# A change to a kernel

A Trainium2 kernel in Tile for eight cores. Each change is traced through the code before it is run; then its result is given, and at the end why.

## The inputs

From the reference program:

~~~python
D_MODEL = 1024
BATCH = 1
SEQ = 2048
DEPTH = 1
PLE_DIM = 256
RWKV_HEADS = 8
RWKV_HEAD_DIM = 64
RWKV_WIDTH = RWKV_HEADS * RWKV_HEAD_DIM
DECAY_LORA = 64
AAA_LORA = 64
MV_LORA = 32
GATE_LORA = 128
LNX_EPS = 64e-5
SWA_Q_HEADS = 8
SWA_KV_HEADS = 2
SWA_HEAD_DIM = 64
SWA_GROUP = SWA_Q_HEADS // SWA_KV_HEADS
SWA_WIDTH = SWA_Q_HEADS * SWA_HEAD_DIM
SWA_KV_WIDTH = SWA_KV_HEADS * SWA_HEAD_DIM
WINDOW = 128
BLOCK = 128
ATTN_SCALE = 1.0 / math.sqrt(SWA_HEAD_DIM)
REL_BUCKETS = 32
REL_MAX_DIST = 128
MIX_WIDTH = RWKV_WIDTH + SWA_WIDTH
D_FF = 4 * D_MODEL
NORM_EPS = 1e-6
RWKV_COLS = 3 * RWKV_WIDTH + DECAY_LORA + AAA_LORA + GATE_LORA
SWA_COLS = SWA_WIDTH + 2 * SWA_KV_WIDTH
IN_COLS = RWKV_COLS + SWA_COLS
kernel_name = "hymba_rwkv7_swa_sink_hybrid"
_drawn_inputs = setup_float32
def setup_float32(seed: int = 0) -> dict:
    key = jax.random.key(0)
    ks = iter(jax.random.split(key, 40))
    f32 = jnp.float32
    def nrm(shape, scale):
        return jax.random.normal(next(ks), shape, f32) * scale
    def gain(shape):
        return 1.0 + nrm(shape, 0.05)
    L, Lm1 = DEPTH, DEPTH - 1
    return {
        "x": nrm((BATCH, SEQ, D_MODEL), 1.0),
        "p": nrm((DEPTH, BATCH, SEQ, PLE_DIM), 1.0),
        "norm_mix_g": gain((L, D_MODEL)),
        "w_in": nrm((L, D_MODEL, IN_COLS), D_MODEL ** -0.5),
        "mu_shift": jax.random.uniform(next(ks), (L, RWKV_COLS), f32),
        "w0": jax.random.uniform(next(ks), (L, RWKV_WIDTH), f32, -5.0, 0.0),
        "w_up": nrm((L, DECAY_LORA, RWKV_WIDTH), 0.1),
        "a0": nrm((L, RWKV_WIDTH), 0.1),
        "a_up": nrm((L, AAA_LORA, RWKV_WIDTH), 0.5 * AAA_LORA ** -0.5),
        "g_up": nrm((L, GATE_LORA, RWKV_WIDTH), GATE_LORA ** -0.5),
        "vres_down": nrm((Lm1, D_MODEL, MV_LORA), D_MODEL ** -0.5),
        "mu_vres": jax.random.uniform(next(ks), (Lm1, MV_LORA), f32),
        "v0": 1.0 + nrm((Lm1, RWKV_WIDTH), 0.1),
        "vres_up": nrm((Lm1, MV_LORA, RWKV_WIDTH), 0.5 * MV_LORA ** -0.5),
        "k_k": 0.85 + nrm((L, RWKV_WIDTH), 0.05),
        "k_a": 1.0 + nrm((L, RWKV_WIDTH), 0.05),
        "r_k": nrm((L, RWKV_HEADS, RWKV_HEAD_DIM), 0.1),
        "lnx_g": gain((L, RWKV_WIDTH)),
        "lnx_b": nrm((L, RWKV_WIDTH), 0.01),
        "sinks": nrm((L, SWA_Q_HEADS), 1.0),
        "rel_bias": nrm((REL_BUCKETS, SWA_Q_HEADS), 0.5),
        "w_out": nrm((L, MIX_WIDTH, D_MODEL), MIX_WIDTH ** -0.5),
        "norm_mlp_g": gain((L, D_MODEL)),
        "w_ff_up": nrm((L, D_MODEL, D_FF), D_MODEL ** -0.5),
        "w_ff_down": nrm((L, D_FF, D_MODEL), D_FF ** -0.5),
        "ple_proj": nrm((L, PLE_DIM, D_MODEL), PLE_DIM ** -0.5),
        "ple_norm_g": gain((L, D_MODEL)),
        "ple_gate": nrm((L, D_MODEL, D_MODEL), D_MODEL ** -0.5),
        "final_norm_g": gain((D_MODEL,)),
    }
def setup_float32(seed=0):
    import zlib
    import numpy as np
    out = dict(_drawn_inputs(seed))
    spreads = {}
    factors = {'w_up': 3.183,
     'a0': 3.799,
     'k_k': 14.715,
     'k_a': 2.73,
     'lnx_g': 3.455,
     'lnx_b': 30.276,
     'sinks': 8.0,
     'ple_norm_g': 3.36,
     'rel_bias': 3.228}
    for name, (base, spread) in spreads.items():
        noise = np.random.default_rng([zlib.crc32(name.encode()), seed]).standard_normal(out[name].shape)
        drawn = base * np.exp(spread * noise) if base else spread * noise
        out[name] = __import__('jax').numpy.asarray(drawn.astype(out[name].dtype))
    for name, factor in factors.items():
        out[name] = (out[name] * factor).astype(out[name].dtype)
    return out
def setup_inputs():
    return {k: jnp.asarray(v).astype(jnp.bfloat16) for k, v in setup_float32(0).items()}
~~~

## The kernel

This version passes the check below. Parts that the changes do not touch are left out, as marked.

~~~python
import math
from contextlib import ExitStack
import ml_dtypes
import numpy as np
import concourse.bass as bass
from concourse import mybir
from concourse.libnrt import PhysicalAddress, get_dma_mask_from_physical, logical_to_physical_core_id
F32 = mybir.dt.float32
BF = mybir.dt.bfloat16
ACT = mybir.ActivationFunctionType
OP = mybir.AluOpType
AX = mybir.AxisListType
# ... lines 13 to 54 left out
def kernel(tc, ins, outs):
# ... lines 56 to 62 left out
    V, S, G, PE = nc.vector, nc.scalar, nc.gpsimd, nc.tensor
    def dbg(name, ap):
        if DBG is not None:
            d = nc.dram_tensor("dbg_" + name, list(ap.shape), ap.dtype, kind="Internal")
            nc.sync.dma_start(out=d[tuple(slice(None) for _ in ap.shape)], in_=ap)
            DBG.append("dbg_" + name)
    with (
        tc.sbuf_pool(name="keep", bufs=1) as kp,
# ... lines 71 to 73 left out
    ):
# ... lines 75 to 81 left out
        rp = rwx.enter_context(tc.sbuf_pool(name="rw", bufs=1))
# ... lines 83 to 87 left out
        xin = kp.tile([128, 2, 1024], BF, name="xin")
        W = rp.tile([128, 2, 4, 4, 128], BF, name="W")
        BK = rp.tile([128, 4, 4, 2, 64], BF, name="BK")
        AR = rp.tile([128, 4, 4, 2, 64], BF, name="AR")
        xh = W[:, 0, 0:2].rearrange("p a c t -> p (a c t)")
        xd = ins["x"][0]
        cb = kp.tile([128, 1280], BF, name="cb")
        ident, center, ones = cb[:, 0:128], cb[:, 128:256], cb[:, 256:384]
        mmk, ndk, adk, aok, scanm, flip = cb[:, 384:512], cb[:, 512:640], cb[:, 640:768], cb[:, 768:896], cb[:, 896:1152], cb[:, 1152:1280]
        flag = kp.tile([128, 10], F32, name="flag")
        pr = kp.tile([58, 128], BF, name="pr")
# ... lines 99 to 104 left out
        def row(eng, nm):
            src = ins[nm][0]
# ... lines 107 to 112 left out
        wcol = {}
        win_d = ins["w_in"][0].rearrange("(k p) c -> p k c", p=128)
        def load_win(gi):
            c = order[gi]
            t = wtiles[gi // 2][:, :, (gi % 2) * 256 : (gi % 2) * 256 + 256]
            nc.sync.dma_start(out=t, in_=win_d[:, :, c : c + 256])
            for half in range(2):
                wcol[c + 128 * half] = t[:, :, half * 128 : half * 128 + 128]
        lw = rp.tile([128, 2, 512], BF, name="lw")
        V.memset(lw[:], 0.0)
        gup = rp.tile([128, 512], BF, name="gup")
        hot = rp.tile([33, 768], BF, name="hot")
        rb = rp.tile([33, 8], BF, name="rb")
        snk = rp.tile([128, 8], BF, name="snk")
# ... lines 127 to 133 stand in the diff
        nc.sync.dma_start(out=xh, in_=xd[bass.ds((pid * 256 + 1920) % 2048, 128), :])
        S.dma_start(out=cb[:], in_=big_d[:, :])
        row(S, "norm_mix_g")
        row(S, "mu_shift")
        row(S, "w0")
        nc.sync.dma_start(out=flag[:], in_=flag_d[bass.ds(pid, 1), :].to_broadcast([128, 10]))
        row(G, "a0")
        row(G, "k_k")
        row(G, "k_a")
        row(G, "r_k")
        load_win(0)
        load_win(1)
        row(nc.sync, "lnx_g")
        row(nc.sync, "lnx_b")
        row(nc.sync, "norm_mlp_g")
        load_win(2)
        nc.sync.dma_start(out=lw[0:64, 0], in_=ins["w_up"][0])
        nc.sync.dma_start(out=lw[64:128, 1], in_=ins["a_up"][0])
        nc.sync.dma_start(out=gup[:], in_=ins["g_up"][0])
# ... lines 153 to 156 left out
        nc.sync.dma_start(out=rb[0:32, :], in_=ins["rel_bias"][:, :])
        nc.sync.dma_start(out=snk[:], in_=ins["sinks"][0:1, :].to_broadcast([128, 8]))
        nc.sync.dma_start(out=pin[:], in_=ins["p"][0, 0][bass.ds(pid * 256, 256), :].rearrange("(t p) f -> p t f", p=128))
        nc.sync.dma_start(out=wple[:], in_=ins["ple_proj"][0].rearrange("(k p) f -> p k f", p=128))
        nc.sync.dma_start(out=gple[:], in_=ins["ple_norm_g"][0:1, :].to_broadcast([128, 1024]))
        nc.sync.dma_start(out=gfin[:], in_=ins["final_norm_g"][:].unsqueeze(0).to_broadcast([128, 1024]))
# ... lines 163 to 166 left out
        wout_d = ins["w_out"][0].rearrange("(k p) f -> p k f", p=128)
        wup_d = ins["w_ff_up"][0].rearrange("(k p) f -> p k f", p=128)
        wdn_d = ins["w_ff_down"][0].rearrange("(k p) f -> p k f", p=128)
        wg_d = ins["ple_gate"][0].rearrange("(k p) f -> p k f", p=128)
        wout = [stream(wp, "w8k", wout_d, False, i, 5) for i in range(2)]
        wup = [stream(wp, "w8k", wup_d, False, i, 5) for i in range(3)]
        prm = kp.tile([128, 58], F32, name="prm")
        pb = bank("prb", BF, tag="sol")
        PE.transpose(pb[:, 0:58], pr[:], ident[0:58, 0:58])
        V.tensor_copy(out=prm[:], in_=pb[:, 0:58])
        nhalf = kp.tile([128, 8], F32, name="nhalf")
        V.memset(nhalf[:], -0.5)
        I32 = mybir.dt.int32
        def rstd(out, in_, eps, scale=1.0):
            n = out.free_size() if hasattr(out, "free_size") else int(np.prod(out.shape[1:]))
            nw = kp.tile([128, 3, 16], F32, name="nw", bufs=3)
# ... lines 183 to 186 left out
            for it in range(NEWTON):
                V.scalar_tensor_tensor(out=t, in0=y, scalar=-0.5, in1=y, op0=OP.mult, op1=OP.mult)
                V.tensor_mul(out=t, in0=t, in1=x)
                if it == NEWTON - 1 and scale != 1.0:
                    V.tensor_scalar(out=t, in0=t, scalar1=1.5, scalar2=scale, op0=OP.add, op1=OP.mult)
# ... lines 192 to 194 left out
        epsc = kp.tile([128, 2], F32, name="epsc")
        V.memset(epsc[:, 0:1], 64e-5)
        V.memset(epsc[:, 1:2], 1e-6)
        def rstda(out, in_, bias):
            S.activation(out=out, in_=in_, func=ACT.Ln, bias=bias)
            S.activation(out=out, in_=out, func=ACT.Exp, scale=-0.5)
# ... lines 201 to 205 left out
        prx = kp.tile([128, 40], F32, name="prx")
        o1 = off["mu_shift"]
        V.tensor_scalar(out=prx[:, 0:14], in0=prm[:, o1 : o1 + 14], scalar1=-1.0, scalar2=1.0, op0=OP.mult, op1=OP.add)
        o1 = off["w0"]
        V.tensor_scalar(out=prx[:, 14:22], in0=prm[:, o1 : o1 + 8], scalar1=0.5, scalar2=None, op0=OP.mult)
        o1 = off["k_a"]
        V.tensor_scalar(out=prx[:, 22:26], in0=prm[:, o1 : o1 + 4], scalar1=0.5, scalar2=None, op0=OP.mult)
        V.tensor_scalar(out=prx[:, 26:30], in0=prm[:, o1 : o1 + 4], scalar1=-0.5, scalar2=1.0, op0=OP.mult, op1=OP.add)
        rkm = rp.tile([128, 4, 128], BF, name="rkm")
        for j in range(4):
            V.tensor_scalar(out=rkm[:, j], in0=ones, scalar1=par("r_k", j), scalar2=None, op0=OP.mult)
        if True:
            ss = kp.tile([128, 3], F32, name="ss")
            rs = kp.tile([128, 3], F32, name="rs")
# ... lines 220 to 222 left out
            for t in (1, 2, 0):
# ... lines 224 to 226 left out
                else:
                    S.activation(out=junk, in_=xs[t], func=ACT.Square, scale=1.0 / 32.0, accum_out=ss[:, t : t + 1])
# ... lines 229 to 233 left out
            hT = rp.tile([128, 8, 384], BF, name="hT")
            for k in range(8):
                b = bank("hTb", tag=("sol", "swa")[k % 2])
                for t in (1, 2, 0):
                    PE.matmul(b[:, t * 128 : t * 128 + 128], lhsT=xs[t][:, k * 128 : k * 128 + 128], rhs=dg[:, t], start=True, stop=True, skip_group_check=True)
# ... lines 239 to 242 left out
            def proj(blk, out):
# ... lines 244 to 249 left out
                V.scalar_tensor_tensor(out=out, in0=b[:, 1:257], scalar=prx[:, blk : blk + 1], in1=m[:], op0=OP.mult, op1=OP.add)
            xwa = rp.tile([128, 256], BF, name="xwa")
            xg = rp.tile([128, 256], BF, name="xg")
            proj(12, xwa[:])
            S.activation(out=xwa[0:64, :], in_=xwa[0:64, :], func=ACT.Tanh)
            proj(13, xg[:])
            S.activation(out=xg[:], in_=xg[:], func=ACT.Tanh, scale=0.5)
            V.tensor_scalar(out=xg[:], in0=xg[:], scalar1=0.5, scalar2=0.5, op0=OP.mult, op1=OP.add)
            vT = rp.tile([128, 4, 256], BF, name="vT")
            Pend = rp.tile([128, 4, 4], F32, name="Pend")
            E = rp.tile([128, 4, 256], BF, name="E")
            Fb = rp.tile([128, 4, 256], BF, name="Fb")
            GT = rp.tile([128, 4, 4, 64], BF, name="GT")
            BKT = rp.tile([128, 4, 4, 128], BF, name="BKT")
            UV = rp.tile([128, 2, 4, 4, 64], BF, name="UV")
            Rf = rp.tile([128, 4, 4, 64], BF, name="Rf")
            idp = rp.tile([128, 4, 4, 64], BF, name="idp")
            Rg = rp.tile([128, 4, 256], BF, name="Rg")
            Z = rp.tile([128, 5, 4, 128], BF, name="Z")
            XK = rp.tile([128, 4, 4, 128], BF, name="XK")
            zero = rp.tile([128, 512], BF, name="zero")
            V.memset(zero[:], 0.0)
            V.memset(UV[:], 0.0)
            V.memset(Z[:, 0], 0.0)
            id4 = ident.unsqueeze(1).to_broadcast([128, 4, 128])
            idr = rp.tile([128, 4, 64], BF, name="idr")
            for h in range(2):
                q = slice(h * 64, h * 64 + 64)
                G.tensor_copy(out=idr[q], in_=ident[q, q].unsqueeze(1).to_broadcast([64, 4, 64]))
                G.tensor_copy(out=Z[q, 0, :, 64:128], in_=idr[q])
# ... lines 280 to 289 left out
            def m4(out, lhsT, rhs, start=True, stop=True):
                for c in range(4):
                    PE.matmul(out[:, c * 128 : c * 128 + 128], lhsT=lhsT[:, c], rhs=rhs[:, c], start=start, stop=stop, skip_group_check=True)
# ... lines 293 to 295 left out
            def evict(out, in_):
# ... lines 297 to 299 left out
                else:
                    S.copy(out=out, in_=in_)
            tags = dict(AD="t1", A4="t1", ET="t1", N2="t3", X0="t3", X3="t3", A2="t4", X1="t4", AO="t6", X2="t6")
# ... lines 303 to 307 left out
            def step(j, name, lhsT, rhs, add=None, out=None):
# ... lines 309 to 316 left out
                else:
                    if add is not None:
                        PE.matmul(b[:], lhsT=ident, rhs=add.rearrange("p j t -> p (j t)"), start=True, stop=False, skip_group_check=True)
                    m4(b, lhsT, rhs, start=add is None)
                    S.copy(out=t, in_=v4(b))
                return t
            def cstep(j, name, lhsT, rhs, add=None, block=None):
                b = bank(name + "_b", tag=("sol", "prep")[j % 2])
                fold = add is not None and j % 2 == 1
                if fold:
                    PE.matmul(b[:, 0:256], lhsT=ident, rhs=add.rearrange("p j t -> p (j t)"), start=True, stop=False, skip_group_check=True)
                for c in range(4):
                    PE.matmul(b[:, c * 64 : c * 64 + 64], lhsT=lhsT[:, c], rhs=rhs[:, c], start=not fold, stop=True, skip_group_check=True)
                b4 = b[:, 0:256].rearrange("p (j t) -> p j t", j=4)
                t = None if block is not None else sp.tile([128, 4, 64], BF, name=name, tag="c" + name, bufs=4)[:]
                for q in half if block is not None else [slice(0, 128)]:
                    dst = block[q, :, q] if block is not None else t
                    if j % 2:
                        S.copy(out=dst, in_=b4[q])
# ... lines 336 to 340 left out
            half = [slice(0, 64), slice(64, 128)]
            def prep_a(j):
                def tt(name, dt=BF):
                    return sp.tile([128, 256], dt, name=name, bufs=2)
                rT, kT, taT, Pc, Pi, kn, k2, tmp, tmp2 = (tt(n) for n in ("rT", "kT", "taT", "Pc", "Pi", "kn", "k2", "tmp", "tmp2"))
                sq = k2
                th, L = tt("th", F32), tt("L", F32)
                Pp = PPt[j % 2]
                proj(j, rT[:])
                proj(4 + j, kT[:])
                proj(8 + j, vT[:, j])
                bw = bank("lw_b")
                PE.matmul(bw[:, 0:256], lhsT=lw[:, 0, j * 128 : j * 128 + 128], rhs=xwa[:], start=True, stop=True)
# ... lines 354 to 360 stand in the diff
                S.activation(out=Pc[:], in_=L[:], func=ACT.Exp)
                S.activation(out=Pi[:], in_=L[:], func=ACT.Exp, scale=-1.0)
                S.activation(out=ch(Pp[:])[:, :, 1:64], in_=ch(L[:])[:, :, 0:63], func=ACT.Exp)
                S.activation(out=Pend[:, j], in_=ch(L[:])[:, :, 63], func=ACT.Exp)
                S.activation(out=sq[:], in_=kT[:], func=ACT.Square, scale=par("k_k", j))
                bs = bank("ss_b")
                rf = sp.tile([128, 4], F32, name="rnf", bufs=2)
                rnb = sp.tile([128, 4], BF, name="rnb", bufs=2)
                for tb in range(2):
                    PE.matmul(bs[:, tb * 2 : tb * 2 + 2], lhsT=sq[:, tb * 128 : tb * 128 + 128], rhs=ones[:, 0:128:64], start=True, stop=True, skip_group_check=True)
                V.tensor_scalar(out=rf[:], in0=bs[:, 0:4], scalar1=1e-24, scalar2=None, op0=OP.max)
                G.tensor_tensor(out=rnb[:], in0=rf[:], in1=nhalf[:, 0:4], op=OP.pow)
                rn2 = sp.tile([128, 4, 64], BF, name="rn2", bufs=2)
                G.tensor_copy(out=rn2[:], in_=rnb[:].unsqueeze(2).to_broadcast([128, 4, 64]))
                S.activation(out=tmp[:], in_=taT[:], func=ACT.Identity, scale=prx[:, 22 + j : 23 + j], bias=prx[:, 26 + j : 27 + j])
                V.tensor_scalar(out=tmp2[:], in0=taT[:], scalar1=-0.5, scalar2=-0.5, op0=OP.mult, op1=OP.add)
                return rT, kT, Pc, Pi, kn, k2, tmp, tmp2, rn2, Pp
            def prep_b(j, st):
# ... lines 379 to 381 left out
                for tb in range(2):
                    PE.matmul(bn[:, tb * 128 : tb * 128 + 128], lhsT=rn2[:, tb * 2 : tb * 2 + 2].rearrange("p a t -> p (a t)"), rhs=ident, start=True, stop=True, skip_group_check=True)
# ... lines 384 to 388 left out
                for h in range(2):
                    q = half[h]
# ... lines 391 to 400 left out
            def front(j):
                ND, AB = NDt[j], ABt[j]
                bm = [bank("mm_b", tag="sol") for h in range(2)]
                for c in range(4):
                    for h in range(2):
                        q = half[h]
# ... lines 407 to 410 left out
                ba = [bank("a_b", tag="sol") for h in range(2)]
                for c in range(4):
                    for h in range(2):
                        q = half[h]
                        PE.matmul(ba[h][q, c * 64 : c * 64 + 64], lhsT=AR[q, j, c, 0, :], rhs=BK[q, j, c, h, :], start=True, stop=True)
                D1 = sp.tile([128, 4, 64], BF, name="D1", bufs=4)
                for h in range(2):
                    q = half[h]
# ... lines 419 to 421 left out
                    S.copy(out=AB[q, :, q], in_=ba[h][q, 0:256].rearrange("p (j t) -> p j t", j=4))
                bv = bank("v_b", tag="sol")
                for c in range(4):
                    for h in range(2):
                        PE.matmul(bv[half[1 - h], c * 64 : c * 64 + 64], lhsT=vT[:, j, c * 64 : c * 64 + 64], rhs=center[:, half[h]], start=True, stop=True, skip_group_check=True)
                for h in range(2):
                    q = half[1 - h]
                    S.copy(out=UV[q, h, j], in_=bv[q, 0:256].rearrange("p (j t) -> p j t", j=4))
# ... lines 430 to 432 left out
                S.copy(out=BKT[:, j], in_=bt[:, 0:512].rearrange("p (j t) -> p j t", j=4))
# ... lines 434 to 437 left out
            def x0(j, m):
                bx = bank("x0_b", tag=("sol", "prep")[j % 2])
                for c in range(4):
                    for h in range(2):
                        q = half[h]
                        PE.matmul(bx[q, c * 128 : c * 128 + 64], lhsT=AR[:, j, c, 0, :], rhs=ident[:, q], start=True, stop=True, skip_group_check=True)
                        PE.matmul(bx[q, c * 128 + 64 : c * 128 + 128], lhsT=W[:, h, j, c, 0:64], rhs=UV[:, h, j, c, :], start=True, stop=True, skip_group_check=True)
                m["X0"] = sol("X0")[:]
                (S.copy if j % 2 else V.tensor_copy)(out=m["X0"], in_=v4(bx))
# ... lines 447 to 452 left out
            def back(j):
                for h in range(2):
                    q = half[h]
# ... lines 456 to 458 left out
                for h in range(2):
                    q = half[h]
                    PE.matmul(bg[h][q, 0:256], lhsT=ident[q, q], rhs=idp[q, j].rearrange("p j t -> p (j t)"), start=True, stop=False, skip_group_check=True)
                for c in range(4):
                    for h in range(2):
                        q = half[h]
                        PE.matmul(bg[h][q, c * 64 : c * 64 + 64], lhsT=XK[q, j, c, 0:64], rhs=BKT[q, j, c, q], start=False, stop=True, skip_group_check=True)
                for h in range(2):
                    q = half[h]
                    PE.matmul(br[h][q, 0:256], lhsT=ident[q, q], rhs=AR[q, j, :, 1, :], start=True, stop=False, skip_group_check=True)
                for c in range(4):
                    for h in range(2):
                        q = half[h]
                        last = PE.matmul(br[h][q, c * 64 : c * 64 + 64], lhsT=XK[q, j, c, 0:64], rhs=W[q, h, j, c, 64:128], start=False, stop=True, skip_group_check=True)
                for h in range(2):
                    q = half[h]
                    evict(GT[q, j], bg[h][q, 0:256].rearrange("p (j t) -> p j t", j=4))
                    evict(Rf[q, j], br[h][q, 0:256].rearrange("p (j t) -> p j t", j=4))
                return last
            wv8 = rp.tile([8, 768], BF, name="wv8")
            for i in range(2):
                b = bank("rel_b", tag="swa")
                PE.matmul(b[0:8, 0:384], lhsT=rb[:], rhs=hot[:, i * 384 : i * 384 + 384], start=True, stop=True)
                V.tensor_copy(out=wv8[:, i * 384 : i * 384 + 384], in_=b[0:8, 0:384])
            G.dma_start(out=wd[:, :], in_=wv8[:])
            biasN = rp.tile([128, 8, 256], BF, name="biasN")
            biasT = rp.tile([128, 2, 8, 128], BF, name="biasT")
            G.dma_start(out=biasN[:], in_=bass.AP(wd, 384, [[1, 128], [768, 8], [1, 256]]))
            for kb in range(2):
                G.dma_start(out=biasT[:, kb], in_=bass.AP(wd, 129 - 128 * kb, [[1, 128], [768, 8], [1, 128]]))
            biasP = rp.tile([128, 8, 128], BF, name="biasP")
# ... lines 490 to 495 stand in the diff
                    st[j] = prep_a(j)
                elif job[0] == "B":
# ... lines 498 to 503 stand in the diff
                    if nm == "X0":
                        x0(j, m)
                    elif nm == "X4":
                        step(j, nm, m[lt], m[rh], add=m[add], out=XK[:, j])
                    elif nm in ("D2", "D3", "Yd", "D4"):
                        m[nm] = cstep(j, nm, m[lt], m[rh], add=m[add] if add else None, block=D4t[j] if nm == "D4" else None)
                    else:
                        m[nm] = step(j, nm, m[lt], m[rh], add=m[add] if add else None)
            for j in range(4):
                last = back(j)
            qT = rp.tile([128, 4, 256], BF, name="qT")
            for j in range(4):
                b = bank("q_b", tag="swa")
# ... lines 517 to 520 left out
            kTT = rp.tile([128, 2, 384], BF, name="kTT")
# ... lines 522 to 525 left out
            S.copy(out=kTT[:, 0], in_=b[:, 0:384])
            for h in range(2):
                G.dma_start(out=kTT[half[h], 1], in_=kTT[half[1 - h], 0])
            va = rp.tile([128, 3, 2, 66], BF, name="va")
# ... lines 530 to 534 left out
            S.copy(out=va[:, :, :, 0:64], in_=b[:, 0:384].rearrange("p (t g d) -> p t g d", t=3, g=2))
# ... lines 536 to 540 left out
            nmx = rp.tile([128, 2, 2, 4], BF, name="nmx")
            nsk = rp.tile([128, 2, 4], BF, name="nsk")
            esk = rp.tile([128, 2, 2, 4], F32, name="esk")
            swT = kp.tile([128, 4, 256], BF, name="swT")
# ... lines 545 to 547 left out
            def local_states():
                for c2 in range(2):
                    b = bank("lz_b", tag="sol")
                    for i in range(2):
                        for j in range(4):
                            for h in range(2):
                                q = half[h]
                                col = i * 256 + j * 64
                                PE.matmul(b[q, col : col + 64], lhsT=BKT[:, j, c2 * 2 + i, q], rhs=UV[:, h, j, c2 * 2 + i, :], start=True, stop=True, skip_group_check=True)
                    evict(LZ[:, c2 * 2 : c2 * 2 + 2], b[:].rearrange("p (c j t) -> p c j t", c=2, j=4))
            def chain(c):
                bz = [bank("z_b", tag="sol") for h in range(2)]
                for j in range(4):
                    for h in range(2):
                        q = half[h]
                        if c < 3:
                            PE.matmul(bz[h][q, j * 128 : j * 128 + 128], lhsT=GT[q, j, c, :], rhs=Z[q, c, j, :], start=(j == 0), stop=False, skip_group_check=True)
                        else:
                            PE.matmul(bz[h][q, j * 128 : j * 128 + 64], lhsT=GT[q, j, c, :], rhs=Z[q, c, j, 0:64], start=(j == 0), stop=False, skip_group_check=True)
                            PE.matmul(bz[h][q, j * 128 + 64 : j * 128 + 128], lhsT=Z[q, c, j, 64:128], rhs=GT[q, j, c, :], start=False, stop=False, skip_group_check=True)
                for h in range(2):
                    q = half[h]
                    PE.matmul(bz[h][q, :].rearrange("p (j t) -> p j t", j=4)[:, :, 0:64], lhsT=ident[q, q], rhs=LZ[q, c], start=False, stop=True, skip_group_check=True)
                for h in range(2):
                    q = half[h]
                    dst = snd[q] if c == 3 else Z[q, c + 1]
                    last = (V.tensor_copy if c == 3 and h == 0 else S.copy)(out=dst, in_=bz[h][q, :].rearrange("p (j t) -> p j t", j=4))
                return last
            def logits(tb, jj):
                bs = [bank("lg_b", tag=("swa", "prep")[jj]) for h in range(2)]
                for h in range(2):
                    hs = slice(h + 4 * jj, h + 4 * jj + 3, 2)
                    b3 = bs[h][:].rearrange("p (j t) -> p j t", j=2)
                    if tb == 0:
                        PE.matmul(b3[:, :, 0:128], lhsT=flip, rhs=biasP[:, hs, :], start=True, stop=False, skip_group_check=True)
                        PE.matmul(b3[:, :, 128:256], lhsT=flip, rhs=biasN[:, hs, 128:256], start=False, stop=False, skip_group_check=True)
                    else:
                        PE.matmul(bs[h][:], lhsT=flip, rhs=biasN[:, hs, :], start=True, stop=False, skip_group_check=True)
                for i in range(2):
                    for h in range(2):
                        q = half[h]
                        j = jj * 2 + i
                        PE.matmul(bs[h][:, i * 256 : i * 256 + 256], lhsT=qT[q, j, tb * 128 : tb * 128 + 128], rhs=kTT[q, (j // 2) ^ h, tb * 128 : tb * 128 + 256], start=False, stop=True, skip_group_check=True)
                for h in range(2):
                    V.tensor_reduce(out=nmx[:, tb, h, jj * 2 : jj * 2 + 2], in_=bs[h][:].rearrange("p (j t) -> p j t", j=2), axis=AX.X, op=OP.max, negate=True)
                if jj == 1:
                    V.tensor_tensor(out=nmx[:, tb], in0=nmx[:, tb], in1=nsk[:], op=OP.min)
                    V.tensor_sub(out=esk[:, tb], in0=nmx[:, tb], in1=nsk[:])
                    S.activation(out=esk[:, tb], in_=esk[:, tb], func=ACT.Exp)
            PTs = {}
            def probs(tb, kb, tag="swa", hs=(0, 1)):
                if kb == 0:
                    PTs[tb] = rp.tile([128, 2, 2, 512], BF, name="PT", bufs=2)
                PT = PTs[tb]
                bs = {h: bank("lt_b", tag=tag) for h in hs}
                t0 = (tb + kb) * 128
                for h in hs:
                    PE.matmul(bs[h][:], lhsT=flip, rhs=biasT[:, kb, h:8:2, :], start=True, stop=False, skip_group_check=True)
                    for j in range(4):
                        PE.matmul(bs[h][:, j * 128 : j * 128 + 128], lhsT=nmx[:, tb, h, j : j + 1].to_broadcast([128, 128]), rhs=ident, start=False, stop=False, skip_group_check=True)
                for j in range(4):
                    for h in hs:
                        q = half[h]
                        PE.matmul(bs[h][:, j * 128 : j * 128 + 128], lhsT=kTT[q, (j // 2) ^ h, t0 : t0 + 128], rhs=qT[q, j, tb * 128 : tb * 128 + 128], start=False, stop=True, skip_group_check=True)
                for h in hs:
                    S.activation(out=PT[:, kb, h], in_=bs[h][:], func=ACT.Exp, bias=flag[:, 1:2] if (tb == 0 and kb == 0) else 0.0)
            sos = {}
            def pv(tb):
                PT = PTs[tb]
                so = sos[tb] = xp.tile([128, 4, 2, 64], BF, name="so", bufs=2)
                for h in range(2):
                    b = bank("pv_b", tag="swa")
                    for j in range(4):
                        for kb in range(2):
                            PE.matmul(b[:, j * 66 : j * 66 + 65], lhsT=PT[:, kb, h, j * 128 : j * 128 + 128], rhs=va[:, tb + kb, j // 2, 0:65], start=(kb == 0), stop=(kb == 1))
# ... lines 623 to 627 left out
            def swt(tb):
                b = bank("swt_b", BF, tag="swa")
                for j in range(4):
                    PE.transpose(b[:, j * 128 : j * 128 + 128], sos[tb][:, j].rearrange("p h d -> p (h d)"), ident)
                S.copy(out=swT[:, :, tb * 128 : tb * 128 + 128], in_=b[:, 0:512].rearrange("p (j t) -> p j t", j=4))
            Y = []
            def local_outputs(h):
                Y.append(bank(("yE", "yO")[h], tag="prep"))
                PE.matmul(Y[h][:], lhsT=zero[:, 0:128], rhs=zero[:], start=True, stop=False, skip_group_check=True)
                for c in range(4):
                    t0 = (c % 2) * 64
                    for j in range(4):
                        col = (c // 2) * 256 + j * 64
                        PE.matmul(Y[h][t0 : t0 + 64, col : col + 64], lhsT=W[:, h, j, c, 64:128], rhs=UV[:, h, j, c, :], start=False, stop=False, skip_group_check=True)
            def state_outputs(c):
                t0 = (c % 2) * 64
                for j in range(4):
                    for h in range(2):
                        q = half[h]
                        col = (c // 2) * 256 + j * 64
# ... lines 648 to 660 stand in the diff
                    PE.matmul(pq[h][q, 0:256], lhsT=ident[q, q], rhs=allz[q, r, :, 0:64], start=True, stop=False, skip_group_check=True)
                for j in range(4):
                    for h in range(2):
                        q = half[h]
                        rhs = Sp[q, r, j, :] if r > 1 else allz[q, 0, j, 0:64]
                        PE.matmul(pq[h][q, j * 64 : j * 64 + 64], lhsT=allz[q, r, j, 64:128], rhs=rhs, start=False, stop=True, skip_group_check=True)
                for h in range(2):
                    q = half[h]
                    (S.copy if h else V.tensor_copy)(out=Sp[q, r + 1], in_=pq[h][q, 0:256].rearrange("p (j t) -> p j t", j=4))
                if r == 1:
                    G.tensor_scalar(out=S0[:], in0=allz[:, 0, :, 0:64], scalar1=flag[:, 3:4], scalar2=None, op0=OP.mult)
                if r < 5:
                    pick = xp.tile([128, 4, 64], BF, name="pick", bufs=2)
                    G.tensor_scalar(out=pick[:], in0=Sp[:, r + 1], scalar1=flag[:, 3 + r : 4 + r], scalar2=None, op0=OP.mult)
                    G.tensor_add(out=S0[:], in0=S0[:], in1=pick[:])
                else:
                    V.scalar_tensor_tensor(out=S0[:], in0=Sp[:, r + 1], scalar=flag[:, 3 + r : 4 + r], in1=S0[:], op0=OP.mult, op1=OP.add)
            def carried_outputs():
                for tb in range(2):
                    for j in range(4):
                        for h in range(2):
                            q = half[h]
                            col = tb * 256 + j * 64
                            if tb:
                                PE.matmul(Y[h][:, col : col + 64], lhsT=Rg[q, j, 128:256], rhs=S0[q, j, :], start=False, stop=True, skip_group_check=True)
                            else:
                                PE.matmul(Y[h][0:64, col : col + 64], lhsT=Rf[q, j, 0, :], rhs=S0[q, j, :], start=False, stop=True, skip_group_check=True)
                                PE.matmul(Y[h][64:128, col : col + 64], lhsT=Rg[q, j, 64:128], rhs=S0[q, j, :], start=False, stop=True, skip_group_check=True)
            yT = kp.tile([128, 4, 256], BF, name="yT")
            yhs = {}
            def norm(tb):
# ... lines 692 to 694 left out
                for h in range(2):
                    S.activation(out=sqy[:, h], in_=y3[h], func=ACT.Square, scale=0.125)
# ... lines 697 to 717 left out
            def embed_in():
                for tb in range(2):
                    b = bank("pT_b", BF, tag="swa")
                    for k in range(2):
                        PE.transpose(b[:, k * 128 : k * 128 + 128], pin[:, tb, k * 128 : k * 128 + 128], ident)
                    V.tensor_copy(out=pT[:, tb], in_=b[:, 0:256].rearrange("p (k t) -> p k t", k=2))
            def embed(tb):
                for n in range(2):
                    b = bank("e_b", tag="prep")
                    for k in range(2):
                        PE.matmul(b[:], lhsT=pT[:, tb, k], rhs=wple[:, k, n * 512 : n * 512 + 512], start=(k == 0), stop=(k == 1))
                    V.tensor_copy(out=er[:, tb, n * 512 : n * 512 + 512], in_=b[:])
            def embed_norm(tb):
                es = sc[:, 4 + tb : 5 + tb]
                S.activation(out=jk[:], in_=er[:, tb], func=ACT.Square, scale=1.0 / 32.0, accum_out=es)
# ... lines 733 to 749 left out
            def residual(tb):
                for n in range(2):
                    S.activation(out=jk[:, 0:512], in_=ob[tb, n][:], func=ACT.Square, scale=1.0 / 32.0, accum_out=sc[:, tb * 2 + n : tb * 2 + n + 1])
# ... lines 753 to 757 left out
            def normed(tb):
                tsl = slice(tb * 128, tb * 128 + 128)
                gm = prm[:, off["norm_mlp_g"] : off["norm_mlp_g"] + 8]
                for i in range(2):
                    b = bank("ut_b", tag="sol")
                    for k in range(4):
                        kk = i * 4 + k
                        PE.matmul(b[:, k * 128 : k * 128 + 128], lhsT=x1[:, tb, kk * 128 : kk * 128 + 128], rhs=dgx[:, tb], start=True, stop=True, skip_group_check=True)
                    if i == 0:
                        V.tensor_mul(out=uT[:, 0:4, tsl], in0=b[:].rearrange("p (k t) -> p k t", k=4), in1=gm[:, 0:4].unsqueeze(2).to_broadcast([128, 4, 128]))
                    else:
                        for k in range(4):
                            S.mul(out=uT[:, 4 + k, tsl], in_=b[:, k * 128 : k * 128 + 128], mul=gm[:, 4 + k : 5 + k])
            with tc.manual_schedule(engines={mybir.EngineType.PE}):
                local_states()
                chain(0)
                logits(0, 0)
                chain(1)
# ... lines 776 to 784 stand in the diff
                    cc.wait_inc(recv, inc, acquire=[allz[:]])
# ... lines 786 to 829 stand in the diff
        dbg("x1", x1[:])
        rwx.close()
        with tc.sbuf_pool(name="ff", bufs=1, reuse_waits="tile") as fp:
            wup += [stream(fp, "wB", wup_d, False, i, 5) for i in range(3, 8)]
            wdn = [stream(fp, "wB", wdn_d, True, i, 5) for i in range(2)]
            wdn += [stream(wp, "w8k", wdn_d, True, i, 5) for i in range(2, 7)]
            wdn += [stream(fp, "wB", wdn_d, True, 7, 5)]
# ... lines 837 to 846 stand in the diff
                S.activation(out=r[:], in_=b[:], func=ACT.Relu)
                V.tensor_mul(out=hid[:, f2 * 2 : f2 * 2 + 2].rearrange("p a t -> p (a t)"), in0=r[:], in1=r[:])
            embed_norm(0)
            embed_norm(1)
            outd = outs[0][0].rearrange("(r t p) f -> t p r f", r=8, p=128)
            def down(tb, n, mid=None):
                a = bank("dn_b", tag="prep")
                for f in range(32):
                    if f == 12 and mid is not None:
                        mid()
                    PE.matmul(a[:], lhsT=hid[:, f, tb * 128 : tb * 128 + 128], rhs=wdn[f // 4][:, f % 4, n * 512 : n * 512 + 512], start=(f == 0), stop=(f == 31))
                return a
            def tail(tb):
# ... lines 860 to 869 left out
                def transposed(n, acc):
# ... lines 871 to 875 left out
                    S.copy(out=x2T[:, n * 4 : n * 4 + 4], in_=b[:, 0:512].rearrange("p (k t) -> p k t", k=4))
# ... lines 877 to 887 left out
                for i, (lo, hi) in enumerate(blocks):
# ... lines 889 to 891 left out
                    S.activation(out=gt[:, nsl], in_=g, func=ACT.Tanh, scale=0.5)
                    V.scalar_tensor_tensor(out=gt[:, nsl], in0=gt[:, nsl], scalar=1.0, in1=ep[:, tb, nsl], op0=OP.add, op1=OP.mult)
                    V.tensor_add(out=x2[:, nsl], in0=x2[:, nsl], in1=gt[:, nsl])
                    S.activation(out=jk[:, nsl], in_=x2[:, nsl], func=ACT.Square, scale=1.0 / 32.0, accum_out=sq[:, i : i + 1])
# ... lines 896 to 927 left out
~~~

## The check

Each version is built for the chip and then run in the instruction-level simulator with its race detector on. The run must end, and the outputs must be finite and agree with the reference within bounds. A version can fail by a data race, a semaphore race, a deadlock, NaN or inf, wrong values, a read of memory that it has not written, or a refusal by the build. The simulator fills memory that was never written with NaN and refuses most reads of bytes that still belong to an earlier tile. Tile gives a tile its slot at its first write; tiles of one tag take their slots in the order in which the code first writes them, while other ready work may be reordered; a deadlock over slots is found when the kernel is built.

## Change 1, to the kernel above

~~~diff
--- before.py
+++ after.py
@@ -127,7 +127,7 @@
         pin = rp.tile([128, 2, 256], BF, name="pin")
         gple = kp.tile([128, 1024], BF, name="gple")
         gfin = kp.tile([128, 1024], BF, name="gfin")
-        wple = rp.tile([128, 2, 1024], BF, name="wple")
+        wple = kp.tile([128, 2, 1024], BF, name="wple")
         V.memset(rb[:], NEG)
         for t in range(2):
             nc.sync.dma_start(out=xin[:, t], in_=xd[bass.ds(pid * 256 + t * 128, 128), :])
@@ -354,7 +354,7 @@
                 ba = bank("la_b")
                 PE.matmul(ba[:, 0:256], lhsT=lw[:, 1, j * 128 : j * 128 + 128], rhs=xwa[:], start=True, stop=True)
                 S.activation(out=th[:], in_=bw[:, 0:256], func=ACT.Tanh, scale=0.5, bias=prx[:, 14 + j : 15 + j])
-                S.activation(out=taT[:], in_=ba[:, 0:256], func=ACT.Tanh, scale=0.5, bias=prx[:, 18 + j : 19 + j])
+                tanhs.append(S.activation(out=taT[:], in_=ba[:, 0:256], func=ACT.Tanh, scale=0.5, bias=prx[:, 18 + j : 19 + j]))
                 c2 = 0.5 * math.exp(-0.5)
                 G.tensor_scalar(out=th[:], in0=th[:], scalar1=1.0, scalar2=-c2, op0=OP.add, op1=OP.mult)
                 V.tensor_tensor_scan(out=L[:], data0=scanm, data1=th[:], initial=0.0, op0=OP.mult, op1=OP.add)
@@ -490,6 +490,7 @@
             V.tensor_scalar(out=biasP[:], in0=biasN[:, :, 0:128], scalar1=flag[:, 1:2], scalar2=None, op0=OP.add)
             ms = []
             st = {}
+            tanhs = []
             for job in ("A0", "A1", "B0", "A2", "F0", "B1", "A3", "F1", "B2", "F2", "B3", "F3"):
                 j = int(job[1])
                 if job[0] == "A":
@@ -498,6 +499,8 @@
                     prep_b(j, st[j])
                 else:
                     ms.append(front(j))
+            with tc.issue_after(tanhs[-1].ins):
+                S.preload_act_table_set("natural_log_exp_and_others")
             for nm, lt, rh, add in chain_steps:
                 for j in range(4):
                     m = ms[j]
@@ -648,13 +651,14 @@
                         PE.matmul(Y[h][t0 : t0 + 64, col : col + 64], lhsT=Rf[q, j, c, :], rhs=Z[q, c, j, 0:64], start=False, stop=False, skip_group_check=True)
             pq = []
             def carry_queries(c):
+                o = 256 if c == 1 else 0
                 for j in range(4):
                     for h in range(2):
                         q = half[h]
-                        PE.matmul(pq[h][q, 256 + j * 64 : 320 + j * 64], lhsT=Z[q, c, j, 64:128], rhs=Rf[q, j, c, :], start=True, stop=True, skip_group_check=True)
-                for h in range(2):
-                    q = half[h]
-                    (S.copy if h else V.tensor_copy)(out=Rg[q, :, c * 64 : c * 64 + 64], in_=pq[h][q, 256:512].rearrange("p (j t) -> p j t", j=4))
+                        PE.matmul(pq[h][q, o + j * 64 : o + j * 64 + 64], lhsT=Z[q, c, j, 64:128], rhs=Rf[q, j, c, :], start=True, stop=True, skip_group_check=True)
+                for h in range(2):
+                    q = half[h]
+                    (S.copy if h else V.tensor_copy)(out=Rg[q, :, c * 64 : c * 64 + 64], in_=pq[h][q, o : o + 256].rearrange("p (j t) -> p j t", j=4))
             def prefix(r):
                 for h in range(2):
                     q = half[h]
@@ -776,9 +780,7 @@
                 logits(0, 1)
                 chain(2)
                 local_outputs(0)
-                last = chain(3)
-                with tc.issue_after(last.ins):
-                    S.preload_act_table_set("natural_log_exp_and_others")
+                chain(3)
                 with tc.collective(replica_groups=GROUPS, shared_outs=[allz[:]], sems=1) as cc:
                     (recv,) = cc.sems
                     inc = cc.remote_dma_broadcast_einops(allz[:].rearrange("p r j t -> p r (j t)"), snd[:].rearrange("p j t -> p (j t)"), remote_sem=recv, repeat="R p f -> S p R f")
@@ -786,44 +788,43 @@
                 logits(1, 0)
                 pq.extend(bank("pq", tag="sol") for h in range(2))
                 carry_queries(1)
+                carry_queries(2)
                 probs(0, 0)
-                carry_queries(2)
                 carry_queries(3)
+                logits(1, 1)
                 prefix(1)
-                logits(1, 1)
+                probs(0, 1, hs=(0,))
                 prefix(2)
-                probs(0, 1, hs=(0,))
+                probs(0, 1, hs=(1,))
                 prefix(3)
-                probs(0, 1, hs=(1,))
+                local_outputs(1)
                 prefix(4)
-                local_outputs(1)
                 state_outputs(1)
+                probs(1, 0, hs=(0,))
+                prefix(5)
                 state_outputs(2)
+                probs(1, 0, hs=(1,))
+                prefix(6)
                 state_outputs(3)
-                prefix(5)
                 pv(0)
-                prefix(6)
-                probs(1, 0)
                 carried_outputs()
                 norm(0)
                 norm(1)
                 probs(1, 1)
                 swt(0)
-                embed_in()
                 outproj(0, 0)
                 gate(0)
                 pv(1)
                 gate(1)
+                swt(1)
                 outproj(1, 0)
-                swt(1)
                 residual(0)
                 outproj(0, 1)
+                normed(0)
                 outproj(1, 1)
                 residual(1)
-                embed(0)
-                normed(0)
-                embed(1)
                 normed(1)
+                embed_in()
         dbg("yT", yT[:])
         dbg("swT", swT[:])
         dbg("ep", ep[:])
@@ -837,10 +838,12 @@
             wgate = [stream(fp, "wB", wg_d, False, i, 5) for i in range(2)]
             hid = fp.tile([128, 32, 256], BF, name="hid")
             for f2 in range(16):
+                if f2 in (5, 7):
+                    embed(f2 // 2 - 2)
                 b = bank("up_b", tag=("sol", "swa")[f2 % 2])
                 for i in range(2):
                     f = f2 * 2 + i
-                    for t0, t1 in ((0, 128), (128, 256)) if f2 < 2 else ((0, 256),):
+                    for t0, t1 in ((0, 128), (128, 256)) if f2 < 4 else ((0, 256),):
                         for k in range(8):
                             PE.matmul(b[:, i * 256 + t0 : i * 256 + t1], lhsT=wup[f // 4][:, k, (f % 4) * 128 : (f % 4) * 128 + 128], rhs=uT[:, k, t0:t1], start=(k == 0), stop=(k == 7), skip_group_check=True)
                 r = fp.tile([128, 512], BF, name="relu", bufs=3)
~~~

### Trace

1. Hunks in order.
- `wple` moves from pool `rp` to `kp`: [128, 2, 1024] BF, 4096 bytes per partition.
- `prep_a` appends its `taT` Tanh to `tanhs`; `tanhs = []` is set before the job loop.
- The table preload moves from after `chain(3)` to after the job loop, tied to `tanhs[-1].ins`.
- `carry_queries` uses columns 256:512 for c=1 and 0:256 for c=2, 3 in the two `pq` banks.
- The PE order changes; `probs(1, 0)` becomes two calls, `hs=(0,)` and `hs=(1,)`; `embed_in` moves to the end.
- `embed(0)` and `embed(1)` move into the feed-forward loop at f2 = 5 and 7 (tag "prep").
- The split of the token range grows from f2 < 2 to f2 < 4.

2. `wple`. `embed` reads `wple[:, k, n * 512 : n * 512 + 512]`, and now does so after `rwx.close()`, which ends `rp`. The tile lies in `kp`, which stays open, and the load `nc.sync.dma_start(out=wple[:], ...)` still uses that name. In the first phase the sum of `rp` and `kp` is unchanged. In the second phase 4 KiB are added; the total cannot be formed from the printed lines. `pin` remains in `rp`, and `embed_in` still runs before the close. The declarations of `pT` and `er` are left out.

3. `tanhs`. Is the name bound when `prep_a` runs? `tanhs = []` stands above the loop, and the first "A0" job runs below it, so the closure finds it. Four A jobs append; `tanhs[-1]` is the entry of j=3. `.ins` was taken from a ScalarE copy's result before, in `last.ins`, so the kind of object fits. Later ScalarE functions printed in this stretch are Copy, Exp and Square. The Trainium skill's page "ScalarE: Activation LUTs" says cheap functions sit in every set and that this set holds exp and ln, and that the compiler places a load before any activation needing another set. The preload therefore affects time, not values.

4. `carry_queries`. For c=1, o=256: the matmuls write `pq[h][q, 256 + j*64 : 320 + j*64]`, j=3 ending at 512. The copy reads 256:512. For c=2, o=0: columns 0 to 255, copied from 0:256. For c=3 the same columns again.
Does c=3 overwrite c=2 before its copy? Same tile and same columns, so Tile orders the copy first. Does c=2's `start=True` destroy c=1's data? The page "PSUM — Partial Sum Buffer" states that `first_mm` clears bits and not data, and c=1's products were single start/stop matmuls, with nothing left to accumulate. Then `prefix(1)` opens 0:256 with `start=True`, after c=3's copy. The values survive. Z[3] comes from `chain(2)`, which is earlier.

5. Prefix order. Calls remain 1, 2, 3, 4, 5, 6. `Sp[:, r]` is written by call r-1 for r > 1. `S0` starts at r == 1 and ends at r=6, before `carried_outputs`. `state_outputs(1)` follows `local_outputs(1)`, so `Y[1]` exists and its zeroing matmul with `start=True` comes first. `logits(1, 1)` stands before every `probs(1, ...)`, so `nmx[:, 1]` is complete.

6. The split of `probs(1, 0)`. Does the function tolerate two calls with kb=0? Its first lines are
`if kb == 0:`
`PTs[tb] = rp.tile([128, 2, 2, 512], BF, name="PT", bufs=2)`.
The test is on kb alone and does not look at `hs`. By hand:
- `probs(0, 0)`: tile PT#1, stored in PTs[0]; Exp writes `[:, 0, 0]` and `[:, 0, 1]`.
- `probs(0, 1, hs=(0,))` and `hs=(1,)`: kb=1, no new tile; PT#1 gets `[:, 1, 0]` and `[:, 1, 1]`. The earlier split was harmless for that reason.
- `probs(1, 0, hs=(0,))`: tile PT#2, PTs[1]; Exp writes only `[:, 0, 0]`.
- `probs(1, 0, hs=(1,))`: kb is 0 again, so PTs[1] is replaced by PT#3; Exp writes only `[:, 0, 1]`.
- `probs(1, 1)`: default hs=(0, 1); PT#3 gets `[:, 1, 0]` and `[:, 1, 1]`.
PT#3's quarter `[:, 0, 0]`, 512 elements or 1024 bytes per partition, is written by no instruction.

7. Is that quarter read? `pv(1)` sets `PT = PTs[tb]`, which is PT#3. Its loop at h=0, j=0, kb=0 takes `lhsT=PT[:, 0, 0, 0:128]`, and j=3 takes `PT[:, 0, 0, 384:512]`. So all of the missing quarter enters the PV matmul, as the very first operand. No printed line fills it between.

8. What lies under those bytes? The tag has two slots. PT#1 keeps one until `pv(0)`. PT#2 has no reader, so its only accessor is its own Exp and its slot can be released after that. PT#3 may take that slot, in which case the bytes hold the wanted numbers by accident, but they belong to PT#2 and not to PT#3. Should PT#3 take PT#1's slot, the bytes are the tb=0 probabilities. Either way they hold an earlier tile's data, and the simulator refuses such a read.

9. Can slots deadlock before that? If PT#3 takes PT#2's slot, nothing waits for `pv(0)`. If it had to wait for PT#1, its Exp would wait on `pv(0)`, with one "swa" bank held by `lt_b`. `pv(0)` needs `pv_b` banks of that tag, and the number of "swa" banks is left out. A cycle would need both the worse slot choice and too few banks; with PT#2 free after its Exp it does not arise.

10. Feed-forward part. At f2=5, `5 // 2 - 2` = 0; at f2=7, `7 // 2 - 2` = 1; both precede `embed_norm(0)` and `embed_norm(1)`, which read `er`. `e_b` uses "prep", while `up_b` uses "sol" and "swa". For f2=3, f reaches 7, `wup[1]`, and the two ranges cover 0:256 of `uT`; each range is its own group with k=0 opening and k=7 closing, run one after the other. These hold.

11. Weighing. The certain fault is in step 6: the second kb=0 call discards the tile holding head half 0 of the second block, and `pv(1)` reads bytes that its tile never received. It occurs on every schedule and well before the output is compared. Wrong values would require the read to be allowed; a slot deadlock is possible only under unseen bank counts. The forecast is a refused read of another tile's data.

Verdict before the run: it reads memory that it has not written, or goes out of bounds (chance of passing: 4 in 100).

### Result

The version read memory that it had not written, or went out of bounds.

~~~text
concourse.bass_interp.WorkerFailure: Worker process crashed during simulation: 1 (exit code 1), 2 (exit code 1), 3 (exit code 1), 4 (exit code 1), 5 (exit code 1), 6 (exit code 1), 7 (exit code 1), 8 (exit code 1)
Worker 1 raised RuntimeError: Attempt to read data for sbuf tensor PT_1940 (id: 232) accessed memory that's potentially conflicting with
- PT_1907 (line 603, id: 231)
(The other workers' errors are in this exception's `raised`, and on stderr.)
~~~

## Trying a fix

Step 6 of the trace already found this fault, and steps 7 and 8 its read. In the message, PT_1940 (id 232) is the tile of the second `probs(1, 0, ...)` call, read by `pv(1)` where it was never written; PT_1907 (line 603, id 231) is an earlier tile of the tag whose bytes lie there.

~~~diff
--- before.py
+++ after.py
@@ -600,5 +600,5 @@
             PTs = {}
             def probs(tb, kb, tag="swa", hs=(0, 1)):
-                if kb == 0:
+                if tb not in PTs:
                     PTs[tb] = rp.tile([128, 2, 2, 512], BF, name="PT", bufs=2)
                 PT = PTs[tb]
~~~

With `if tb not in PTs:` each token block gets one tile, so both halves of `probs(1, 0)` and `probs(1, 1)` fill all four quarters before `pv(1)`. Two tiles meet two slots, so no slot waits for `pv(0)`. Other printed splits use kb=1 and stay sound. What remains is what the early stop hid: `embed` after `rwx.close()`, where the pools of `pT` and `er` are left out, and 4 KiB more of `kp` beside the feed-forward pool, though the build already accepted that total. Chance of passing: 86 in 100.

The patched version passed the check.

The run confirms one PT tile per token block: the refused read is gone, and `embed` after `rwx.close()` with the larger `kp` also passed. The patch cures the fault and gives up no part of the change; the split of `probs(1, 0)` stays. It does not prove each hunk alone, nor show which slot the third tile had; the patched version was not run on a chip. No printed line needs the same mending.

## Why change 1 failed

The deciding rule comes from the check: most reads of bytes that still belong to an earlier tile are refused, the read of `PT` by the PV matmul among them, whatever numbers those bytes hold. Before the change, `probs(1, 0)` was one call with the default `hs=(0, 1)`, so its single allocation under `if kb == 0:` received both halves.

On a chip (not run), if the slot is the second tile's, the bytes would likely still hold the wanted probabilities; in the first tile's slot they would be tb=0's. The outcome there is unclear.

The trace in hindsight. The forecast was right, and by the true cause: step 6 decided it, with step 7 confirming the read. The count of three PT tiles in two slots and the 1024 missing bytes per partition hold.

Step 3 is incomplete: "Later ScalarE functions printed in this stretch are Copy, Exp and Square" omits the `ACT.Identity` into `tmp` in `prep_a` and `S.mul` in `normed`; nothing in the result turns on it.

Step 8 left the slot open; the consecutive ids make the second tile's slot likely. Step 9 rested on a left-out bank count; a program was built and simulated, so no slot deadlock was found at build. Step 2's second-phase space also passed the build. The patched version bears out steps 4 and 5 for the simulator, since it differs from the failing one only in the condition before the allocation.

To carry over. When a call to a helper is split by an index subset, check whether the helper allocates its tile under a condition that ignores that index; count the tiles created and which part of the last one each call writes before the reader uses all of it.
